# A change to a kernel

A Trainium2 kernel in raw Bass. Each change is traced through the code before it is run; then its result is given, and at the end why.

## The inputs

From the reference program:

~~~python
D_MODEL = 1024
BATCH = 1
SEQ = 256
DEPTH = 2
HEAD_DIM = 64
N_DIFF_HEADS = 4
DIFF_V_DIM = 2 * HEAD_DIM
DIFF_QK = N_DIFF_HEADS * 2 * HEAD_DIM
DIFF_WIDTH = N_DIFF_HEADS * DIFF_V_DIM
N_FOX_HEADS = 8
FOX_WIDTH = N_FOX_HEADS * HEAD_DIM
N_BUCKETS = 32
MAX_DISTANCE = 128
Q_BLOCK = 128
N_KEYS = 128
N_EXPERTS = N_KEYS * N_KEYS
PEER_HEADS = 8
PEER_TOPK = 16
PEER_QDIM = 256
PEER_HALF = PEER_QDIM // 2
TOKEN_BLOCK = 128
EPS = 1e-6
IN_SIZES = (DIFF_QK, DIFF_QK, DIFF_WIDTH, FOX_WIDTH, FOX_WIDTH, FOX_WIDTH, N_FOX_HEADS, D_MODEL, D_MODEL)
IN_WIDTH = sum(IN_SIZES)
N_META = 16
BLOCK = 128
MLA_HEADS = 4
Q_LORA = 256
KV_LORA = 256
QK_NOPE = 128
QK_ROPE = 64
QK_HEAD = QK_NOPE + QK_ROPE
V_HEAD = 128
MLA_WIDTH = MLA_HEADS * V_HEAD
RET_HEADS = 4
RET_HEAD = 128
RET_WIDTH = RET_HEADS * RET_HEAD
MIX_WIDTH = MLA_WIDTH + RET_WIDTH
IN_SIZES_2 = (Q_LORA, KV_LORA, QK_ROPE, RET_WIDTH, RET_WIDTH, RET_WIDTH, RET_WIDTH)
N_IN = sum(IN_SIZES_2)
ROPE_BASE = 10000.0
def setup_inputs(seed=0):
    out = dict(first_inputs(seed))
    for name, value in second_inputs(seed + 1).items():
        if name != "x":
            out[name + "_2"] = value
    return out
def setup_inputs(seed=0):
    import zlib
    import numpy as np
    out = dict(_drawn_inputs(seed))
    spreads = {}
    factors = {'norm2_g': 4.837,
     'q_a_norm_g_2': 6.656,
     'kv_a_norm_g_2': 2.85,
     'q_norm_g_2': 6.089,
     'k_norm_g_2': 6.881,
     'mla_out_norm_g_2': 3.222,
     'ret_norm_g_2': 5.749,
     'ret_norm_b_2': 5.63,
     'ffn_norm_g_2': 3.385}
    for name, (base, spread) in spreads.items():
        noise = np.random.default_rng([zlib.crc32(name.encode()), seed]).standard_normal(out[name].shape)
        drawn = base * np.exp(spread * noise) if base else spread * noise
        out[name] = __import__('jax').numpy.asarray(drawn.astype(out[name].dtype))
    for name, factor in factors.items():
        out[name] = (out[name] * factor).astype(out[name].dtype)
    return out
~~~

## The kernel

This version passes the check below. Parts that the changes do not touch are left out, as marked.

~~~python
import math
from contextlib import ExitStack
import numpy as np
import concourse.bass as bass
from concourse import mybir
ALU = mybir.AluOpType
ACT = mybir.ActivationFunctionType
AX = mybir.AxisListType
F32 = mybir.dt.float32
U32 = mybir.dt.uint32
P = 128
D = 1024
KC = D // P
SEQ = 256
META = 16
T2 = SEQ + META
# ... lines 17 to 36 left out
TILE = 4096
RING = 3
TILES1 = 18
# ... lines 40 to 47 left out
C1_N1, C1_N2, C1_SUB, C1_LAM, C1_BF, C1_LI, C1_FF, C1_KEY = 0, 8, 16, 17, 273, 274, 276, 340
NC1 = 596
C2_N1, C2_N2, C2_QA, C2_KVA, C2_QG, C2_KG, C2_MO, C2_RG, C2_RB, C2_KPE = 0, 8, 16, 18, 20, 22, 24, 28, 32, 36
NC2 = C2_KPE + KC * 64
K_ID, K_FLIP, K_MASK, K_IOTA, K_OH = 0, 128, 256, 512, 562
# ... lines 53 to 71 left out
def place1(n):
    if n in EARLY1:
        return RING + EARLY1.index(n)
    return n % RING if n < TILES1 else n % 2
# ... lines 76 to 152 left out
        at = units[1].index((1, f"dn{k}"))
# ... lines 154 to 161 left out
TILE_COLS2 = [TILE] * 5 + [3584] + [TILE] * 13 + [FC * P] * 8
# ... lines 163 to 170 left out
def last_order():
# ... lines 172 to 174 left out
    out, done, at = [], 0, 0.0
    for v, c in zip(beside, share):
        at += c
        while done < round(at / sum(share) * pieces):
            out.append("rows")
            done += 1
        out.append(v)
    for c in range(KC):
        if c < 2:
            out.append("rows")
        if c in EARLY:
            out.append(2)
        out.append(1)
    return out + [2] * (STEPS2 - len(EARLY)) + [3] * STEPS2
def program(nc, x_in, meta_in, ws, c1_in, c2_in, fin_g, rel, k1_in, k2_in, euv, out):
    with ExitStack() as ctx:
        def sem(name):
            return ctx.enter_context(nc.semaphore(name))
# ... lines 193 to 215 left out
        wring = sb("wring", [P, 2, TILE])
        xT = sb("xT", [P, KC, T2])
        fing = sb("fing", [P, KC])
        kst = sb("kst", [P, K_OH])
        ones = sb("ones", [P, 1])
        eps = sb("eps", [P, 4])
        ident = kst[:, K_ID:K_ID + P]
        flip = kst[:, K_FLIP:K_FLIP + P]
        mask = kst[:, K_MASK:K_MASK + 2 * P]
        iota = kst[:, K_IOTA:K_IOTA + CAND]
        zeros = eps[:, 2:3].to_broadcast([P, 512])
        with ExitStack() as first:
            sb = region(first, "first")
            cols = sb("cols", [P, NC1])
# ... lines 230 to 237 left out
            dqT, fqT, mgT = qm[:, 0:4, :], qm[:, 4:8, :], qm
            dkT, fkT = sb("dkT", [P, 4, SEQ]), sb("fkT", [P, 4, SEQ])
            dv, fv = sb("dv", [P, 2, 512]), sb("fv", [P, 2, 512])
            ydT, yfT = sb("ydT", [P, 4, P]), sb("yfT", [P, 4, P])
            logit_exp = sb("logit_exp", [P, 4, SEQ])
            nl, ex = logit_exp[:, 0:2, :], logit_exp[:, 2:4, :]
            foT = logit_exp[:, :, :].rearrange("p a n -> p (a n)").rearrange("p (c t) -> p c t", c=KC)
            raw = foT
            prob = sb("prob", [P, 4, SEQ])
            pr, pt = prob[:, 0:2, :], prob[:, 2:4, :]
            fox = prob[0:FH, :, :].rearrange("p a n -> p (a n)")[:, 0:5 * P].rearrange("p (a n) -> p a n", a=5)
            foxc = sb("foxc", [FH, SEQ])
# ... lines 250 to 262 left out
        vm, rvm = ([sb(f"{n}m_{l}", [META, 512]) for l in range(DEPTH)] for n in ("v", "rv"))
# ... lines 264 to 287 left out
        msoft = sb("msoft", [META, 3, MH * META])
        mcol = sb("mcol", [META, 4, MH])
        if used["first"] > used["second"]:
            sb("spare", [P, used["first"] - used["second"]])
        cosR, sinR = (k2st[:, c:c + T2] for c in (K2_CR, K2_SR))
        cosM, sinM = (k2st[0:64, c:c + T2] for c in (K2_CM, K2_SM))
        mask2 = k2st[:, K2_MASK:K2_MASK + T2]
# ... lines 295 to 313 left out
        with ExitStack() as late:
            sb = tensors(late)
            wlate = sb("wlate", [P, LATE, TILE])
# ... lines 317 to 319 left out
            nl1, ex1, pr1 = (sb(n, [P, 2, T2]) for n in ("nl1", "ex1", "pr1"))
# ... lines 321 to 324 left out
        ring = [wring[:, 0, :], wring[:, 1, :], w3] + early
# ... lines 326 to 331 left out
        A = {n: sem(n) for n in PER_TILE}
        B = {n: sem(n) for n in PER_UNIT}
        b_step, b_cols = sem("b_step"), sem("b_cols")
        a_step, a_lam, a_lexp, a_cols = sem("a_step"), sem("a_lam"), sem("a_lexp"), sem("a_cols")
        u_free, v_free = sem("u_free"), sem("v_free")
        gelu_done, gate_exp, e_acc = sem("gelu_done"), sem("gate_exp"), sem("e_acc")
        diag_done, e_step, e_gmax, e_idx, e_x = (sem(n) for n in (
            "diag_done", "e_step", "e_gmax", "e_idx", "e_x"))
        w_full = [sem(f"w_full{i}") for i in range(RING + len(EARLY1))]
# ... lines 341 to 346 stand in the diff
        def window_order(lead, attend, experts, layer2):
            for s in attend(0):
                yield
            e = experts()
            for k in range(lead * TURN):
                next(e)
                yield
# ... lines 354 to 372 left out
        def tokens_of(tt):
            return slice(META + tt * P, META + (tt + 1) * P)
        class Tile:
            def __init__(self, u):
                self.u, self.l, self.tt = u, u // 2, u % 2
            def at(self, name, k):
                return self.u * PER_TILE[name] + k
            def wait(self, eng, name, k):
                eng.wait_ge(A[name], self.at(name, k))
            def inc(self, ins, name):
                ins.then_inc(A[name], 1)
            def filled(self, eng, group):
                self.wait(eng, "a_pj", GA[group] + 1)
            def evacuated(self, eng, group):
                sem_, k = FREED[group]
                self.wait(eng, sem_, k)
            def bank(self, group):
                return PA[(self.u * NG + GA[group]) % 2]
        class Unit:
            def __init__(self, v):
# ... lines 393 to 396 left out
                self.main = slice(0, P) if self.t else slice(META, T0)
                self.x = slice(T0, T2) if self.t else slice(0, T0)
                self.xmain = tokens_of(self.t)
# ... lines 400 to 404 left out
            def wait(self, eng, name, k):
                eng.wait_ge(B[name], self.at(name, k))
            def inc(self, ins, name):
                ins.then_inc(B[name], 1)
                self.made[name] = self.made.get(name, 0) + 1
            def q(self, group):
                return PLACE2[self.v, group]
            def filled(self, eng, group):
                eng.wait_ge(A["a_pj"], UNITS * NG + self.q(group) + 1)
# ... lines 414 to 429 left out
        def layer2_slot(n):
            if n < DEPTH * TILES2:
                slot = place1(UNITS * TILES1 + n)
                return ring[slot], w_full[slot], 16 * loads1(slot, UNITS * TILES1 + n + 1)
# ... lines 434 to 437 left out
            slot = place1(UNITS * TILES1 + k - LATE)
            return ring[slot], w_full[slot], 16 * (loads1(slot, UNITS * TILES1 + DEPTH * TILES2) + turn)
        def layer2_taken(n):
            v, i = divmod(n, TILES2)
            return UNITS * NG + Unit(v).q(TILE_LAST2[v // DEPTH][i]) + 1
        scratch = nc.dram_tensor("bias_scratch", [DH, 384], F32, kind="Internal")
# ... lines 444 to 457 stand in the diff
            for n in range(2 * DEPTH * TILES2):
                m = n - DEPTH * TILES2
                if n < 2:
                    sp.wait_ge(A["a_pj"], (UNITS - 1) * NG + GA[LAST_GROUP[TILES1 - 2 + n]] + 1)
                elif m < 0:
                    sp.wait_ge(A["a_pj"], layer2_taken(n - 2))
                elif m < LATE:
                    sp.wait_ge(e_x, 2 * UNITS)
                else:
                    sp.wait_ge(A["a_pj"], layer2_taken(n - LATE - 2))
# ... lines 468 to 470 left out
                sp.dma_start(w[:, 0:c], ws[DEPTH * TILES1 + n // TILES2 % DEPTH * TILES2 + i, :, 0:c]).then_inc(full, 16)
            for t in range(2):
                for k in range(0, KC, KC // 2):
                    sp.wait_ge(B["b_x"], Unit(2 * t + 1).at("b_x", 4 + k + KC // 2))
                    sp.dma_start(out[:, k:k + KC // 2, t * P:(t + 1) * P], xT[:, k:k + KC // 2, tokens_of(t)]).then_inc(out_full, 16)
            sp.wait_ge(out_full, 64)
        @block.tensor
        def _(pe):
            def attend(u):
                T = Tile(u)
                l, tt = T.l, T.tt
                n = (tt + 1) * P
                kcol = cols[:, C1_KEY:C1_KEY + 256].rearrange("p (a n) -> p a n", a=2)
                wff = cols[:, C1_FF:C1_FF + KC * FH].rearrange("p (k n) -> p k n", k=KC)
                def weights(t, kcs):
                    i = u * TILES1 + t
                    pe.wait_ge(w_full[place1(i)], 16 * loads1(place1(i), i + 1))
                    return ring[place1(i)].rearrange("p (k n) -> p k n", k=kcs)
                def group(name):
                    q = u * NG + GA[name] - 2
                    if q >= 0:
                        name_, k = FREED[GROUPS_A[q % NG]]
                        pe.wait_ge(A[name_], q // NG * PER_TILE[name_] + k)
                    return T.bank(name)
                def column_sums(name, squares, after, summed):
# ... lines 496 to 501 left out
                    T.inc(m, "a_pj")
                def spread(name, at, k, r):
# ... lines 504 to 507 left out
                    T.inc(m, "a_pj")
                def features(name, w, c0, act, kcs, arriving=None):
                    b = group(name)
                    for c in range(4):
                        for k in range(kcs):
                            if c == 0 and arriving and k in arriving[1]:
                                T.wait(pe, arriving[0], arriving[1][k])
                            m = pe.matmul(b[:, c * P:(c + 1) * P], w[:, k, (c0 + c) * P:(c0 + c + 1) * P], act[:, k, :],
                                          start=k == 0, stop=k == kcs - 1)
                    T.inc(m, "a_pj")
                def tokens(name, w):
# ... lines 519 to 521 left out
                    T.inc(m, "a_pj")
                def scores(i):
                    fo = i >= 2 * DH
                    if i == 0:
                        T.evacuated(pe, "dk")
# ... lines 527 to 529 left out
                    if i == 2 * DH:
                        T.evacuated(pe, "fk")
# ... lines 532 to 535 left out
                    q, k = (fqT, fkT) if fo else (dqT, dkT)
# ... lines 537 to 551 left out
                def values(v):
                    if v == 0:
                        T.evacuated(pe, "fv")
                    T.wait(pe, "a_pt", v + 1)
                    if T.at("a_or", v) > 0:
                        T.wait(pe, "a_or", v)
                    x, c = (dv, v) if v < DH else (fv, (v - DH) // 2)
                    for t in range(tt + 1):
                        m = pe.matmul(O[:, 0:P], x[:, t, c * P:(c + 1) * P], pt[:, v % 2, t * P:(t + 1) * P],
                                      start=t == 0, stop=t == tt)
# ... lines 562 to 571 stand in the diff
                features("dk", weights(1, KC), 0, hA, KC, ("a_h", {k: k + 1 for k in range(KC)}))
                yield
                tokens("dv", weights(2, KC))
                yield
                features("fq", weights(3, KC), 0, hA, KC)
                yield
                features("fk", weights(4, KC), 0, hA, KC)
                b = group("ff")
                pe.wait_ge(a_cols, 16 * (l + 1))
                for k in range(KC):
                    m = pe.matmul(b[0:FH, 0:P], wff[:, k, :], hA[:, k, :], start=k == 0, stop=k == KC - 1)
                T.inc(m, "a_pj")
                yield
                tokens("fv", weights(5, KC))
# ... lines 586 to 592 left out
                for i in range(MAPS + 2):
                    if i < MAPS:
                        scores(i)
                        if i % 4 == 0:
                            w = weights(6 + i // 4, KC)
# ... lines 598 to 601 left out
                        if i % 4 == 3:
                            T.inc(m, "a_pj")
# ... lines 604 to 608 left out
                w = weights(10, 4)
                T.wait(pe, "a_or", DH + FH)
                features("fo0", w, 0, yfT, 4)
                column_sums("dst", [(sqA[:, h, :], h) for h in range(DH)], {0: 3}, False)
                yield
                features("fo1", w, 4, yfT, 4)
                spread("dbc", 10, DH, 2)
                yield
                w = weights(11, 4)
                features("do0", w, 0, ydT, 4, ("a_y", {0: 1}))
                features("do1", w, 4, ydT, 4)
                yield
                features("out0", weights(12, KC), 0, mgT, KC, ("a_y", {0: 2, 4: 3}))
                yield
                features("out1", weights(13, KC), 0, mgT, KC)
                yield
                def queries(t, arriving=None):
                    features(f"wq{t}", weights(14 + t, KC), 0, raw, KC, arriving)
                def key_scores(t):
# ... lines 628 to 632 left out
                    T.inc(m, "a_pj")
                queries(0, ("a_xr", {0: 3, 4: 4}))
# ... lines 635 to 639 left out
                for hf in range(2):
                    b = group(f"hn{hf}")
                    for c in range(4):
                        m = pe.transpose(b[:, c * P:(c + 1) * P], raw[:, 4 * hf + c, :], ident)
                    T.inc(m, "a_pj")
# ... lines 645 to 654 left out
            def experts():
                for q in range(UNITS * GROUPS_TILE):
# ... lines 657 to 665 left out
                    if g == 0 and PE_ROWS[q]:
                        if u:
                            pe.wait_ge(e_x, 2 * u)
# ... lines 669 to 687 left out
            def layer2(v):
# ... lines 689 to 692 left out
                def weights(i, kcs, width=TILE):
                    w, full, n = layer2_slot(v * TILES2 + i)
                    pe.wait_ge(full, n)
                    return w[:, 0:width].rearrange("p (k n) -> p k n", k=kcs)
                def group(name):
                    q = U.q(name) - RING2
                    if q >= 0:
                        w, before = ORDER2[q]
                        Unit(w).evacuated(pe, before)
                    elif q == -RING2:
                        Tile(UNITS - 1).evacuated(pe, GROUPS_A[NG - 1])
                    elif q == 2 - RING2:
                        pe.wait_ge(e_x, 2 * (UNITS - 1))
                    return U.bank(name)
                def done(m):
                    m.then_inc(A["a_pj"], 1)
# ... lines 709 to 721 left out
                def key_spread(b, at):
                    for i in range(2):
                        if not t:
                            pe.matmul(b[:, i * T:i * T + META], stb[:, at + 4 + i:at + 5 + i].to_broadcast([P, P]), ident[:, 0:META],
# ... lines 726 to 737 left out
                def features(name, w, cs, act, kcs, m=P, arriving=None):
                    b = group(name)
                    for i, c in enumerate(cs):
                        for k in range(kcs):
                            if i == 0 and arriving and k in arriving[1]:
                                U.wait(pe, arriving[0], arriving[1][k])
                            x = pe.matmul(b[0:m, i * T:(i + 1) * T], w[:, k, c:c + m], act[:, k, 0:T], start=k == 0,
                                          stop=k == kcs - 1)
                    done(x)
# ... lines 747 to 765 left out
                def meta_scores():
# ... lines 767 to 769 left out
                    for h in range(MH):
                        o = b[0:META, h * META:(h + 1) * META]
                        pe.matmul(o, qn[:, h, 0:META], kn[:, h, 0:META], start=True, stop=False)
                        m = pe.matmul(o, qr[:, h, 0:META], kr[:, h, 0:META], start=False, stop=True)
# ... lines 774 to 907 left out
                features("kpe", cols2[:, C2_KPE:C2_KPE + KC * 64].rearrange("p (k n) -> p k n", k=KC), (0,), hB, KC, 64)
                yield
                w = weights(1, 1, 3584)
# ... lines 911 to 913 left out
                features("qnA", wq, (0, P), cq, 2)
                features("qnB", wq, (2 * P, 3 * P), cq, 2)
# ... lines 916 to 925 left out
                features("qrA", wq, (512, 576), cq, 2, 64)
                features("qrB", wq, (640, 704), cq, 2, 64)
                yield
                features("knA", wkv, (0, P), cq[:, 2:4, :], 2)
                features("knB", wkv, (2 * P, 3 * P), cq[:, 2:4, :], 2)
                yield
                tokens("v", wkv, 512, cq[:, 2:4, :], 2, main, P)
                if not t:
                    tokens("vm", wkv, 512, cq[:, 2:4, :], 2, slice(0, META), META)
                w = weights(2, KC)
# ... lines 936 to 954 left out
                if v == DEPTH:
                    pe.wait_ge(e_x, 2 * UNITS)
# ... lines 957 to 963 left out
                w = weights(3, KC)
                features("rkA", w, (0, P), hB, KC)
# ... lines 966 to 971 left out
                features("rkB", w, (2 * P, 3 * P), hB, KC)
# ... lines 973 to 975 left out
                w = weights(4, KC)
# ... lines 977 to 980 left out
                if not t:
                    tokens("rvm", w, 0, hB, KC, slice(0, META), META)
                w = weights(5, KC)
                features("rgA", w, (0, P), hB, KC)
# ... lines 985 to 994 left out
                features("rgB", w, (2 * P, 3 * P), hB, KC)
# ... lines 996 to 1014 left out
                w = weights(6, KC)
# ... lines 1016 to 1033 left out
                if not t:
                    features("outA", w, (0, P), yT, KC, P, ("b_y", {k: k + 1 for k in range(KC)}))
                    features("outB", w, (2 * P, 3 * P), yT, KC)
                yield
                w = weights(7, KC)
                features("outC", w, (0, P), yT, KC)
                features("outD", w, (2 * P, 3 * P), yT, KC)
                yield
                raw = "b_xr", {k: k + 1 for k in range(KC)}
                w = weights(8, KC)
                features("g0", w, (0, P), xr, KC, P, raw)
                column_sums("st2", both(hB, None), 2)
                yield
                features("u0", w, (2 * P, 3 * P), xr, KC)
# ... lines 1048 to 1050 left out
                for j in range(1, FC // 2):
                    w = weights(8 + j, KC)
                    features(f"g{j}", w, (0, P), hB, KC, P, ("b_h", {k: KC + k + 1 for k in range(KC)}) if j == 1 else None)
                    features(f"u{j}", w, (2 * P, 3 * P), hB, KC)
                    yield
                for c in range(KC):
                    w = weights(8 + FC // 2 + c, FC, FC * P)
                    first = ("b_act", {k: k // 2 + 1 for k in range(FC)}) if c == 0 else None
                    features(f"dn{c}", w, (0,), actT, FC, P, first)
# ... lines 1060 to 1067 left out
        def _(act):
            def attend(u):
                T = Tile(u)
                l, tt = T.l, T.tt
                n = (tt + 1) * P
                tx, own = tokens_of(tt), slice(tt * P, (tt + 1) * P)
                def out(name, dst, scale=1.0):
                    T.filled(act, name)
                    src = T.bank(name)[:]
                    if len(dst.shape) == 3:
                        src = src.rearrange("p (a n) -> p a n", a=dst.shape[1])
                    T.inc(act.activation(dst, src, ACT.Copy, scale=scale), "a_evac")
                def square(hf):
                    T.inc(act.activation(sqA[:, 4 * hf:4 * hf + 4, :], xT[:, 4 * hf:4 * hf + 4, tx], ACT.Square), "a_sq")
                def deviation(name):
                    T.filled(act, name)
                    b = T.bank(name)
                    act.activation(st[:, 1:2], b[:, 0:1], ACT.Identity, scale=1.0 / D, bias=eps[:, 0:1])
                    T.inc(act.activation(st[:, 0:1], b[:, 0:1], ACT.Sqrt, scale=1.0 / D, bias=eps[:, 0:1]), "a_evac")
                def exps(i):
# ... lines 1088 to 1090 left out
                    T.inc(act.activation(ex[:, i % 2, 0:n], nl[:, i % 2, 0:n], ACT.Exp, scale=-1.0,
# ... lines 1092 to 1099 left out
                    if v < DH:
                        i = act.activation(ydT[:, v, :], O[:, 0:P], ACT.Copy)
                    else:
                        r = slice(64 * (v % 2), 64 * (v % 2) + 64)
                        i = act.activation(yfT[r, (v - DH) // 2, :], O[r, 0:P], ACT.Copy)
                    T.inc(i, "a_or")
                if u == 0:
# ... lines 1107 to 1120 stand in the diff
                yield
                out("dv", dv[:, tt, :])
                yield
                out("fq", fqT, scale=0.125)
                yield
                out("fk", fkT[:, :, own])
                T.filled(act, "ff")
                T.inc(act.activation(fox[:, 0, :], T.bank("ff")[0:FH, 0:P], ACT.Identity, bias=cols[0:FH, C1_BF:C1_BF + 1]),
# ... lines 1129 to 1133 left out
                T.inc(act.activation(fox[:, 3, :], fox[:, 2, :], ACT.Exp, scale=-1.0), "a_misc")
# ... lines 1135 to 1139 left out
                for i in range(MAPS + 2):
                    if i < MAPS:
                        exps(i)
                        if i % 4 == 3:
                            name = f"gate{i // 4}"
                            T.filled(act, name)
                            T.inc(act.activation(gate[:, i - 3:i + 1, :].rearrange("p c t -> p (c t)"), T.bank(name)[:],
                                                 ACT.Tanh, scale=0.5), "a_evac")
# ... lines 1148 to 1155 left out
                T.inc(act.activation(st[:, 6:6 + DH], first_columns(T.bank("dst"), 0, DH, P), ACT.Sqrt, scale=1.0 / P, bias=eps[:, 0:1]),
# ... lines 1157 to 1164 left out
                def key_scores(t):
                    if u:
                        act.wait_ge(e_idx, PAIRS * (u - 1) + t + 2)
                    out(f"s{t}", keys[:, t, :], scale=st[:, 5:6])
                for hf in range(2):
                    T.wait(act, "a_x", hf + 1)
                    square(hf)
# ... lines 1172 to 1180 left out
                for hf in range(2):
                    out(f"hn{hf}", h2n[:, u % 2, hf * 512:(hf + 1) * 512], scale=st[:, 5:6])
# ... lines 1183 to 1193 left out
                if u == 1:
                    act.dma_start(cols[:, 0:NC1], c1_in[1, :, :]).then_inc(a_cols, 16)
# ... lines 1196 to 1215 left out
            def layer2(v):
# ... lines 1217 to 1220 left out
                n = T2 if t else T0
# ... lines 1222 to 1226 left out
                def copy(name, dst, src, scale=1.0):
                    U.inc(act.activation(dst, src, ACT.Copy, scale=scale), "b_evac")
                def deviation(name, k, first=False):
                    U.filled(act, name)
                    b = U.bank(name)
                    if first:
                        U.inc(act.activation(stb[:, 16:17], b[:, k * P:k * P + 1], ACT.Identity, scale=EPS / D, bias=eps[:, 3:4]), "b_m")
                        U.wait(act, "b_m", 1)
                        act.activation(stb[:, 155:156], b[:, 0:1], ACT.Identity, scale=1.0 / D, bias=stb[:, 16:17])
                        act.activation(stb[:, 152:153], b[:, 0:1], ACT.Sqrt, scale=1.0 / D, bias=stb[:, 16:17])
                    r = slice(1, k + 1) if first else slice(0, k)
                    act.activation(stb[:, 155 + r.start:155 + r.stop], first_columns(b, r.start, r.stop, P), ACT.Identity, scale=1.0 / D, bias=eps[:, 0:1])
                    U.inc(act.activation(stb[:, 152 + r.start:152 + r.stop], first_columns(b, r.start, r.stop, P), ACT.Sqrt, scale=1.0 / D, bias=eps[:, 0:1]),
                          "b_evac")
                def exps(h):
# ... lines 1242 to 1244 left out
                    U.inc(act.activation(ex[:, h % 2, 0:n], nl[:, h % 2, 0:n], ACT.Exp, scale=stb[:, 40 + h:41 + h],
# ... lines 1246 to 1257 left out
                def silu_gate(p):
                    name = f"rg{'AB'[p]}"
                    U.wait(act, "b_rg", p + 1)
                    U.inc(act.activation(sil[:, 2 * p:2 * p + 2, 0:T], (rot1 if t else rot0)[:, :, 0:T], ACT.Tanh, scale=0.5), "b_rt")
                if l == 0:
                    act.wait_ge(e_x, 2 * (3 + t))
# ... lines 1264 to 1267 left out
                for i in range(4):
                    if l:
                        Unit(v - 1).wait(act, "b_x", 4 + 2 * i + 2)
                    square(sqx[:, 2 * i:2 * i + 2, 0:T], xT[:, 2 * i:2 * i + 2, U.x])
                if l == 0:
                    for i in range(KC):
                        m = act.activation((sq2_1 if t else sq2_0)[:, i, :], xT[:, i, U.xmain], ACT.Square, scale=fing[:, i:i + 1])
                        if i % 2:
                            U.inc(m, "b_sq")
                deviation("st1", c, l == 0)
                yield
                for p in range(2):
# ... lines 1280 to 1285 left out
                    act.activation(cq[:, 2 * p, 0:T], b[:, 0, :], ACT.Copy, scale=col((C2_QA, C2_KVA)[p]))
                    copy(name, cq[:, 2 * p + 1, 0:T], b[:, 1, :], scale=col((C2_QA, C2_KVA)[p] + 1))
# ... lines 1288 to 1294 left out
                for p in range(2):
# ... lines 1296 to 1298 left out
                    copy(name, qn[:, 2 * p:2 * p + 2, 0:T], two(U.bank(name)), scale=gq[:, 0:1])
# ... lines 1300 to 1303 left out
                for s in range(c):
                    act.activation(stb[:, 18 + s:19 + s], b[:, (c + s) * P:(c + s) * P + 1], ACT.Sqrt, scale=1.0 / 256, bias=stb[:, 172 + s:173 + s])
                    m = act.activation(stb[:, 16 + s:17 + s], b[:, s * P:s * P + 1], ACT.Identity, scale=EPS / 256, bias=stb[:, 174 + s:175 + s])
                U.inc(m, "b_evac")
                for p in range(2):
# ... lines 1309 to 1311 left out
                    copy(name, qr[:, 2 * p:2 * p + 2, 0:T], two(U.bank(name), 64), scale=gq[0:64, 1:2])
# ... lines 1313 to 1321 left out
                copy("v", v1[:] if t else v0[l][:], U.bank("v")[:], scale=stb[:, 20:21])
                if not t:
                    U.filled(act, "vm")
                    copy("vm", vm[l][:], U.bank("vm")[0:META, :], scale=stb[0:META, 21:22])
# ... lines 1326 to 1328 left out
                for s in range(c):
                    act.activation(stb[:, 24 + 4 * s:28 + 4 * s], first_columns(b, 4 * s, 4 * s + 4, wide(9 * c)), ACT.Sqrt, scale=1.0 / QKH,
# ... lines 1331 to 1333 left out
                U.inc(act.activation(stb[:, 66:66 + 4 * c], stb[:, 58:58 + 4 * c], ACT.Sqrt, scale=1.0 / QKH, bias=eps[:, 0:1]),
# ... lines 1335 to 1342 left out
                if not t:
                    U.wait(act, "b_t", 1)
                    U.inc(act.activation(msoft[:, 0, :], PT[0:META, 0:MH * META], ACT.Copy), "b_pt")
# ... lines 1346 to 1371 left out
                U.inc(act.activation(stb[:, 90:90 + 4 * c], first_columns(U.bank("sm"), 0, 4 * c, wide(4 * c)), ACT.Sqrt, scale=1.0 / P, bias=eps[:, 0:1]),
# ... lines 1373 to 1377 left out
                for s in range(c):
                    m = act.activation(stb[:, 106 + 4 * s:110 + 4 * s], first_columns(U.bank("sr"), 4 * s, 4 * s + 4, wide(4 * c)), ACT.Sqrt, scale=1.0 / P,
# ... lines 1380 to 1383 left out
                for i in range(4):
                    U.wait(act, "b_x", i + 1)
                    square(hB[:, 2 * i:2 * i + 2, 0:T], xT[:, 2 * i:2 * i + 2, U.x])
# ... lines 1387 to 1394 left out
                U.inc(act.activation(gt[:, 0, :, 0:T], gs[:, :, 0:T], ACT.Tanh, scale=0.5), "b_gt")
                yield
                for j in range(1, FC // 2):
# ... lines 1398 to 1400 left out
                    U.inc(act.activation(gt[:, j % 2, :, 0:T], two(U.bank(f"g{j}")), ACT.Tanh, scale=0.5), "b_gt")
                    if j == 1 and v < 2 * DEPTH - 1:
                        U.wait(act, "b_h", 2 * KC)
                        act.dma_start(cols2[:, 0:NC2], c2_in[UNITS2[v + 1][1], :, :]).then_inc(b_cols, 16)
                    yield
                for i in range(KC):
                    yield
# ... lines 1408 to 1414 stand in the diff
                pass
        @block.vector
        def _(dve):
            tt_ = dve.tensor_tensor
            stt = dve.scalar_tensor_tensor
            settled = {"a": 0, "b": 0, "e": 0}
            def step(ins):
# ... lines 1422 to 1430 left out
            def attend(u):
                T = Tile(u)
                l, tt = T.l, T.tt
                n = (tt + 1) * P
                tx, own = tokens_of(tt), slice(tt * P, (tt + 1) * P)
                keyed = slice(P, 2 * P) if tt == 0 else slice(0, 2 * P)
                flat = lambda v: v.rearrange("p c t -> p (c t)")
                def root(group):
                    T.evacuated(dve, group)
                    step(dve.reciprocal(st[:, 2:3], st[:, 0:1]))
                    settle()
                    step(stt(st[:, 3:4], st[:, 1:2], -0.5, st[:, 2:3], ALU.mult, ALU.mult))
                    settle()
                    step(tt_(st[:, 4:5], st[:, 3:4], st[:, 2:3], ALU.mult))
                    settle()
                    T.inc(stt(st[:, 5:6], st[:, 4:5], 1.5, st[:, 2:3], ALU.add, ALU.mult), "a_r")
                def norm(group, gain):
                    T.filled(dve, group)
                    for c in range(KC):
                        T.inc(stt(hA[:, c, :], xT[:, c, tx], cols[:, gain + c:gain + c + 1], T.bank(group)[:, 0:P],
                                  ALU.mult, ALU.mult), "a_h")
                def gained(gain, hf):
                    gains = cols[:, gain + 4 * hf:gain + 4 * hf + 4].unsqueeze(2).to_broadcast([P, 4, P])
                    T.inc(tt_(raw[:, 4 * hf:4 * hf + 4, :], xT[:, 4 * hf:4 * hf + 4, tx], gains, ALU.mult), "a_xr")
                def logits(i):
# ... lines 1456 to 1459 left out
                    T.inc(dve.tensor_tensor_reduce(out=nl[:, i % 2, 0:n], in0=S[i % 2][:, 0:n], in1=b, scale=-1.0,
                                                   scalar=BIG, op0=ALU.add, op1=ALU.min,
                                                   accum_out=nmax[:, i % 2, 0:1]), "a_sr")
                def probs(i):
# ... lines 1464 to 1467 left out
                    if i < 2 * DH and i % 2:
                        step(dve.tensor_scalar(erec[:, p, 0:1], erec[:, p, 0:1], lam[:, 5:6], None, ALU.mult))
                        settle()
                        m = stt(pr[:, v % 2, 0:n], ex[:, p, 0:n], erec[:, p, 0:1], pr[:, v % 2, 0:n], ALU.mult, ALU.add)
                    else:
                        if v >= 2:
# ... lines 1474 to 1479 stand in the diff
                        o = C1_LAM + 128 * a
                        m = dve.tensor_tensor_reduce(out=junk[:, 64 * a:64 * a + 64], in0=cols[:, o:o + 64],
# ... lines 1482 to 1496 stand in the diff
                T.evacuated(dve, "dq")
                T.inc(tt_(dqT, dqT, T.bank("bc1")[:, 0:P].unsqueeze(1).to_broadcast([P, 4, P]), ALU.mult), "a_h")
                yield
                yield
                yield
                yield
# ... lines 1503 to 1506 left out
                if tt == 0:
# ... lines 1508 to 1510 left out
                    tt_(lam[:, 5:6], lam[:, 4:5], cols[:, C1_LI:C1_LI + 1], ALU.subtract)
                    step(tt_(lam[:, 6:7], cols[:, C1_SUB:C1_SUB + 1], cols[:, C1_LI + 1:C1_LI + 2], ALU.mult))
                T.wait(dve, "a_misc", 2)
                step(tt_(fox[:, 4, :], fox[:, 1, :], fox[:, 4, :], ALU.subtract))
                settle()
                T.inc(dve.tensor_tensor_scan(foxc[:, own], eps[0:FH, 1:2].to_broadcast([FH, P]), fox[:, 4, :],
# ... lines 1517 to 1523 stand in the diff
                        f = S[h // 2][:, 256 * (h % 2):256 * (h % 2) + 256]
                        m = tt_(bias[:, h, :], f, mask, ALU.add)
                    m.then_inc(setup_dve, 1)
                    dve.wait_ge(setup_dve, 1)
                yield
                for i in range(MAPS + 2):
# ... lines 1530 to 1545 left out
                for hf in range(2):
                    c = slice(4 * hf, 4 * hf + 4)
                    T.filled(dve, f"do{hf}")
                    T.inc(stt(flat(mgT[:, c, :]), flat(gate[:, c, :]), 1.0, T.bank(f"do{hf}")[:], ALU.add, ALU.mult), "a_do")
                    T.wait(dve, "a_do", hf + 1)
                    T.inc(tt_(mgT[:, c, :], mgT[:, c, :], foT[:, c, :], ALU.add), "a_y")
                yield
                for hf in range(2):
                    x = xT[:, 4 * hf:4 * hf + 4, tx]
                    T.filled(dve, f"out{hf}")
                    T.inc(stt(x, T.bank(f"out{hf}")[:].rearrange("p (c t) -> p c t", c=4), 0.5, x, ALU.mult, ALU.add), "a_x")
                    T.wait(dve, "a_x", hf + 1)
                    gained(C1_N2, hf)
                    yield
                yield
                root("st2")
# ... lines 1562 to 1588 left out
            def best_keys(k, h0=0, h1=2):
                u, t = divmod(k, PAIRS)
                Tile(u).evacuated(dve, f"s{t}")
# ... lines 1592 to 1640 left out
            def expert_sum(u):
                dve.wait_ge(v_free, pe_rows((u + 1) * GROUPS_TILE) + u + 1)
                for hf in range(2):
                    x = xT[:, 4 * hf:4 * hf + 4, tokens_of(u % 2)]
                    total = (S if u == UNITS - 1 else EA)[hf]
                    tt_(x, x, total[:].rearrange("p (c t) -> p c t", c=4), ALU.add).then_inc(e_x, 1)
            def sum_rows(q, first, last):
                for i in range(PE_ROWS[q], GB)[first:last]:
# ... lines 1649 to 1652 left out
                    if n == summed_rows(q // GROUPS_TILE * GROUPS_TILE):
                        if q:
                            dve.wait_ge(e_x, 2 * (q // GROUPS_TILE))
# ... lines 1656 to 1659 left out
            def experts():
                for q in range(TURNS_E * GROUPS):
                    k, g = divmod(q, GROUPS)
                    u = k // PAIRS
                    if q % GROUPS_TILE == 0:
                        Tile(u).evacuated(dve, "hn1")
# ... lines 1666 to 1669 left out
                    for i in range(GB):
# ... lines 1671 to 1673 left out
                        dve.tensor_tensor_reduce(out=r, in0=r, in1=h2n[:, u % 2, :],
                                                 scale=1.0, scalar=0.0, op0=ALU.mult, op1=ALU.add,
# ... lines 1676 to 1710 left out
            def layer2(v):
# ... lines 1712 to 1715 left out
                n = T2 if t else T0
# ... lines 1717 to 1725 left out
                def root(group, k):
                    U.evacuated(dve, group)
                    r, m, a, b = (stb[:, i:i + k] for i in (158, 155, 161, 164))
                    bstep(dve.reciprocal(r, stb[:, 152:152 + k]))
                    bsettle()
                    bstep(stt(a, m, -0.5, r, ALU.mult, ALU.mult))
                    bsettle()
                    bstep(tt_(b, a, r, ALU.mult))
                    if group == "st1":
                        dve.tensor_scalar(stb[:, 172:172 + c], m[:, 0:c], EPS, None, ALU.mult)
                        bstep(dve.tensor_scalar(stb[:, 174:174 + c], m[:, 0:c], EPS * EPS, None, ALU.mult))
                    bsettle()
                    U.inc(stt(stb[:, 167:167 + k], b, 1.5, r, ALU.add, ALU.mult), "b_r")
# ... lines 1739 to 1741 left out
                def gained(W, i):
                    W.inc(dve.tensor_scalar(hB[:, i, 0:T], xT[:, i, U.x], col(C2_N1 + i), None, ALU.mult), "b_h")
# ... lines 1744 to 1837 left out
                if l == 0:
                    dve.wait_ge(b_cols, 16 * (v + 1))
                    dve.wait_ge(e_x, 2 * (3 + t))
# ... lines 1841 to 1925 left out
                if not t:
                    centered("rvm", rvm[l][:], META, 2)
# ... lines 1928 to 1962 left out
                for i in range(4):
                    name = f"out{'ABCD'[i]}"
                    U.filled(dve, name)
                    x = xT[:, 2 * i:2 * i + 2, U.x]
                    U.inc(tt_(x, x, two(U.bank(name)), ALU.add), "b_x")
                    U.wait(dve, "b_x", i + 1)
                    for k in (2 * i, 2 * i + 1):
                        U.inc(dve.tensor_scalar(xr[:, k, 0:T], xT[:, k, U.x], col(C2_N2 + k), None, ALU.mult), "b_xr")
# ... lines 1971 to 1979 left out
                root("st2", c)
# ... lines 1981 to 2006 left out
                for i in range(KC):
                    U.filled(dve, f"dn{i}")
                    x = xT[:, i, U.x]
                    U.inc(stt(x, U.bank(f"dn{i}")[:, 0:T], 0.5, x, ALU.mult, ALU.add), "b_x")
                    if l == 0 and i:
# ... lines 2012 to 2014 left out
                        gained(Unit(v + 1), i - 1)
                        if i == KC - 1:
                            U.wait(dve, "b_x", 4 + KC)
                            gained(Unit(v + 1), i)
# ... lines 2019 to 2029 left out
        def _(pool):
# ... lines 2031 to 2037 left out
            for n in range(UNITS * SLOTS):
# ... lines 2039 to 2045 left out
                if ROWS <= n < ROWS + MORE:
                    pool.wait_ge(A["a_pj"], GA[LAST_GROUP[EARLY1[0] - 1]] + 1)
                elif ROWS - 2 * len(EARLY1) <= n < ROWS:
                    tile = EARLY1[(n - ROWS) // 2 + len(EARLY1)]
                    pool.wait_ge(A["a_pj"], GA[LAST_GROUP[tile]] + 1)
# ... lines 2051 to 2056 left out
def chunks(w, n):
    k = w.shape[0] // P
    return w.reshape(k, P, w.shape[1] // n, n).transpose(2, 1, 0, 3).reshape(w.shape[1] // n, P, k * n)
def padded(t):
    out = np.zeros(t.shape[:-1] + (TILE,), t.dtype)
    out[..., :t.shape[-1]] = t
    return out
def column(v, rows=P):
    return v.reshape(-1, rows).T
def layout_stream(a):
    tiles = []
    for l in range(DEPTH):
# ... lines 2069 to 2075 stand in the diff
        tiles.append(chunks(a["w_out"][l], 512))
        tiles.append(chunks(a["w_query"][l], 512))
    for l in range(DEPTH):
        w = a["w_in_2"][l]
        tiles.append(chunks(w[:, 0:512], 512))
        tiles.append(chunks(w[:, 576:2624], 512))
        q = a["w_q_b_2"][l].reshape(256, MH, QKH)
        q = np.concatenate([q[:, :, :P].reshape(256, -1), q[:, :, P:].reshape(256, -1)], axis=1)
        kv = a["w_kv_b_2"][l].reshape(256, MH, 2 * P)
        kv = np.concatenate([kv[:, :, :P].reshape(256, -1), kv[:, :, P:].reshape(256, -1)], axis=1)
        tiles.append(padded(np.concatenate([chunks(q, 768), chunks(kv, 1024)], axis=2)))
        tiles.append(chunks(a["w_out_2"][l], 512))
        gu = a["w_gate_up_2"][l].reshape(D, 2, DFF // 256, 256).transpose(0, 2, 1, 3).reshape(D, 2 * DFF)
        tiles.append(chunks(gu, 512))
        tiles.append(padded(chunks(a["w_down_2"][l], P)))
    return np.concatenate(tiles, axis=0)
def layout_cols1(a):
    out = np.zeros((DEPTH, P, NC1), np.float32)
    for l in range(DEPTH):
        o = out[l]
        o[:, C1_N1:C1_N1 + 8] = column(a["norm1_g"][l])
        o[:, C1_N2:C1_N2 + 8] = column(a["norm2_g"][l])
        o[:, C1_SUB] = a["diff_subln_g"][l]
        o[:, C1_LAM:C1_LAM + 256] = a["diff_lambda"][l].reshape(1, 256)
# ... lines 2100 to 2103 left out
        o[:, C1_FF:C1_FF + 64] = a["w_in"][l][:, 3072:3080].reshape(KC, P, FH).transpose(1, 0, 2).reshape(P, 64)
        o[:, C1_KEY:C1_KEY + 256] = a["sub_keys"][l].transpose(2, 0, 1).reshape(P, 256)
    return out
def layout_cols2(a):
    out = np.zeros((DEPTH, P, NC2), np.float32)
    for l in range(DEPTH):
        o = out[l]
        for at, name in ((C2_N1, "attn_norm_g_2"), (C2_N2, "ffn_norm_g_2"), (C2_QA, "q_a_norm_g_2"),
                         (C2_KVA, "kv_a_norm_g_2"), (C2_MO, "mla_out_norm_g_2"), (C2_RG, "ret_norm_g_2"),
                         (C2_RB, "ret_norm_b_2")):
            c = column(a[name][l])
            o[:, at:at + c.shape[1]] = c
        for at, name in ((C2_QG, "q_norm_g_2"), (C2_KG, "k_norm_g_2")):
            o[:, at] = a[name][l][:P]
            o[:64, at + 1] = a[name][l][P:]
        o[:, C2_KPE:] = a["w_in_2"][l][:, 512:576].reshape(KC, P, 64).transpose(1, 0, 2).reshape(P, KC * 64)
    return out
def constants1():
# ... lines 2122 to 2134 left out
    k[:BUCKETS, K_OH:K_OH + 384] = bucket[None, :] == np.arange(BUCKETS)[:, None]
    return k
def constants2():
    k = np.zeros((P, NK2), np.float32)
    p = np.arange(P)
    for h in range(RH):
        lg = math.log(1.0 - 2.0 ** (-5.0 - h))
        diff = np.arange(T2)[None, :] - p[:, None]
        k[:, K2_D + T2 * h:K2_D + T2 * (h + 1)] = np.where(diff >= 0, np.exp(np.maximum(diff, 0) * lg), 0.0) * P ** -0.5
    pos = np.arange(T2, dtype=np.float32)
    for dim, c, s in ((128, K2_CR, K2_SR), (64, K2_CM, K2_SM)):
        inv = (np.float32(10000.0) ** (-np.arange(0, dim, 2, dtype=np.float32) / dim)).astype(np.float32)
        ang = (pos[None, :] * inv[:, None]).astype(np.float32)
        k[:dim, c:c + T2] = np.concatenate([np.cos(ang), np.cos(ang)])
        k[:dim, s:s + T2] = np.concatenate([np.sin(ang), -np.sin(ang)])
    k[:, K2_MASK:K2_MASK + T2] = np.where((T0 + p)[:, None] >= np.arange(T2)[None, :], 0.0, NEG)
    return k
def kernel(**inputs):
    import concourse.bacc as bacc
# ... lines 2154 to 2160 stand in the diff
        "cols2": layout_cols2(a),
        "final_g": column(a["final_norm_g"]),
        "rel_bias": a["rel_bias"],
        "const1": constants1(),
        "const2": constants2(),
        "experts": np.concatenate([a["expert_u"], a["expert_v"]], axis=2),
    }
    nc = bacc.Bacc("TRN2", target_bir_lowering=False, num_devices=1, dynamic_dma_scratch_size=4096)
    arrays, args = {}, []
    for name, v in feed.items():
        v = np.ascontiguousarray(v)
        arrays[f"in_{name}"] = v
        args.append(nc.dram_tensor(f"in_{name}", v.shape, mybir.dt.from_np(v.dtype), kind="ExternalInput").ap())
    args.append(nc.dram_tensor("out_x", (P, KC, SEQ), F32, kind="ExternalOutput").ap())
# ... lines 2175 to 2177 left out
    return np.ascontiguousarray(got.transpose(2, 1, 0).reshape(1, SEQ, D))
~~~

## The check

Each version is built for the chip and then run in the instruction-level simulator with its race detector on. The run must end, and the outputs must be finite and agree with the reference within bounds. A version can fail by a data race, a semaphore race, a deadlock, NaN or inf, wrong values, a read of memory that it has not written, or a refusal by the build. The simulator fills memory that was never written with NaN and refuses most reads of bytes that still belong to an earlier tile. The race detector takes semaphore waits and drains, with what follows from them, as order. Queue order serves between TensorE's matmuls and transposes, except in the row-tile case below; on another engine it does not order a compute instruction's write after an earlier compute instruction's read, whatever the distance. It also counts as data races, when nothing orders them, two engines on one PSUM bank and 32-partition quadrant, reads included; two matmuls from different row tiles of one tiling mode into one bank and quadrant; and two Pool instructions in which different Q7 cores both read or both write the same 16 partitions, the cores being counted from each operand's start partition. A wait on an engine's compute instruction covers its earlier compute instructions. Most reads of SBUF or PSUM bytes last written under another tensor's name are refused, padding included.

## Change 1, to the kernel above

~~~diff
--- before.py
+++ after.py
@@ -341,6 +341,7 @@
         late_full = [sem(f"late_full{i}") for i in range(LATE)]
         row_full = [sem(f"row_full{i}") for i in range(ROWS + MORE)]
         x_full, const_full, meta_full, const2_full = (sem(n) for n in ("x_full", "const_full", "meta_full", "const2_full"))
+        gain_full, first_full, kst_full, x1_full = (sem(n) for n in ("gain_full", "first_full", "kst_full", "x1_full"))
         memset_done, setup_dve = sem("memset_done"), sem("setup_dve")
         setup_pe, setup_act = sem("setup_pe"), sem("setup_act")
         scratch_out, scratch_in, out_full = sem("scratch_out"), sem("scratch_in"), sem("out_full")
@@ -444,14 +445,20 @@
         block = ctx.enter_context(nc.Block())
         @block.sync
         def _(sp):
-            sp.dma_start(xT[:, :, META:T2], x_in).then_inc(x_full, 16)
-            sp.dma_start(cols[:, 0:NC1], c1_in[0, :, :]).then_inc(a_cols, 16)
+            sp.dma_start(xT[:, :, tokens_of(0)], x_in[:, 0, :, :]).then_inc(x_full, 16)
+            sp.dma_start(cols[:, 0:C1_LAM], c1_in[0, :, 0:C1_LAM]).then_inc(gain_full, 16)
+            sp.dma_start(ring[0][:, 0:TILE // 2], ws[0, :, 0:TILE // 2]).then_inc(first_full, 16)
             for n in range(UNITS * TILES1):
                 if before1(n) is not None:
                     u, t = divmod(before1(n), TILES1)
                     sp.wait_ge(A["a_pj"], u * NG + GA[LAST_GROUP[t]] + 1)
-                sp.dma_start(ring[place1(n)], ws[n // (2 * TILES1) * TILES1 + n % TILES1, :, :])\
+                at = 0 if n else TILE // 2
+                sp.dma_start(ring[place1(n)][:, at:TILE], ws[n // (2 * TILES1) * TILES1 + n % TILES1, :, at:TILE])\
                   .then_inc(w_full[place1(n)], 16)
+                if n == 0:
+                    sp.dma_start(cols[:, C1_LAM:NC1], c1_in[0, :, C1_LAM:NC1]).then_inc(a_cols, 16)
+                if n == 1:
+                    sp.dma_start(xT[:, :, tokens_of(1)], x_in[:, 1, :, :]).then_inc(x1_full, 16)
                 if n == 8:
                     sp.dma_start(xT[:, :, 0:META], meta_in).then_inc(meta_full, 16)
                     sp.dma_start(fing[:], fin_g).then_inc(meta_full, 16)
@@ -562,10 +569,25 @@
                     T.inc(m, "a_o")
                 column_sums("st1", [(sqA[:, c, :], 0) for c in range(KC)], {0: 1, 4: 2}, True)
                 yield
+                b = group("dq")
                 if u == 0:
-                    pe.wait_ge(const_full, 48)
+                    pe.wait_ge(first_full, 16)
+                    w = ring[0].rearrange("p (a k n) -> p a k n", a=2, k=KC)
+                else:
+                    w = weights(0, 2 * KC).rearrange("p (a k) n -> p a k n", a=2)
+                for c in range(4):
+                    if u == 0 and c == 2:
+                        weights(0, 2 * KC)
+                    for k in range(KC):
+                        if c == 0 and k % 4 == 0:
+                            T.wait(pe, "a_xr", 1 + k // 4)
+                        m = pe.matmul(b[:, c * P:(c + 1) * P], w[:, c // 2, k, c % 2 * P:(c % 2 + 1) * P], raw[:, k, :],
+                                      start=k == 0, stop=k == KC - 1)
+                T.inc(m, "a_pj")
+                if u == 0:
+                    pe.wait_ge(const_full, 32)
                     pe.matmul(PT[0:DH, 0:384], relb[:], onehot, start=True, stop=True).then_inc(setup_pe, 1)
-                features("dq", weights(0, KC), 0, raw, KC, ("a_xr", {0: 1, 4: 2}))
+                    pe.wait_ge(kst_full, 16)
                 yield
                 spread("bc1", 5, 1, 1)
                 yield
@@ -1107,14 +1129,18 @@
                     act.wait_ge(x_full, 16)
                 if u >= 2:
                     act.wait_ge(e_x, 2 * (u - 1))
+                if u == 1:
+                    act.wait_ge(x1_full, 16)
                 square(0)
                 square(1)
+                if u == 0:
+                    act.dma_start(kst[:], k1_in[:, 0:K_OH]).then_inc(kst_full, 16)
                 deviation("st1")
+                yield
+                out("dq", dqT, scale=0.125)
                 if u == 0:
                     act.wait_ge(setup_pe, 1)
                     act.activation(gvec, PT[0:DH, 0:384], ACT.Copy).then_inc(setup_act, 1)
-                yield
-                out("dq", dqT, scale=0.125)
                 yield
                 yield
                 out("dk", dkT[:, :, own])
@@ -1408,7 +1434,6 @@
                 U.check(["b_evac", "b_m", "b_bc", "b_sq", "b_sk", "b_e", "b_pt", "b_or", "b_rt", "b_gt", "b_me"])
             act.dma_start(onehot, k1_in[0:BUCKETS, K_OH:NK1]).then_inc(const_full, 16)
             act.dma_start(relb[:], rel).then_inc(const_full, 16)
-            act.dma_start(kst[:], k1_in[:, 0:K_OH]).then_inc(const_full, 16)
             act.wait_ge(memset_done, 1)
             act.activation(st[:, 15:16], eps[:, 0:1], ACT.Sqrt)
             for _ in window_order(1, attend, experts, layer2):
@@ -1474,6 +1499,19 @@
                             T.wait(dve, "a_t", v - 1)
                         m = dve.tensor_scalar(pr[:, v % 2, 0:n], ex[:, p, 0:n], erec[:, p, 0:1], None, ALU.mult)
                     T.inc(m, "a_p")
+                if u == 0:
+                    dve.wait_ge(gain_full, 16)
+                    dve.wait_ge(x_full, 16)
+                else:
+                    if u == 1:
+                        dve.wait_ge(x1_full, 16)
+                    dve.wait_ge(a_cols, 16 * (l + 1))
+                    Tile(u - 1).filled(dve, "wq3")
+                if u >= 2:
+                    dve.wait_ge(e_x, 2 * (u - 1))
+                for hf in range(2):
+                    gained(C1_N1, hf)
+                root("st1")
                 if tt == 0:
                     dve.wait_ge(a_cols, 16 * (l + 1))
                     for a in range(2):
@@ -1482,15 +1520,6 @@
                                                      in1=cols[:, o + 64:o + 128], scale=1.0, scalar=0.0, op0=ALU.mult,
                                                      op1=ALU.add, accum_out=lam[:, a:a + 1])
                     m.then_inc(a_lam, 1)
-                if u == 0:
-                    dve.wait_ge(x_full, 16)
-                else:
-                    Tile(u - 1).filled(dve, "wq3")
-                if u >= 2:
-                    dve.wait_ge(e_x, 2 * (u - 1))
-                for hf in range(2):
-                    gained(C1_N1, hf)
-                root("st1")
                 yield
                 yield
                 norm("bc1", C1_N1)
@@ -1517,7 +1546,7 @@
                                              foxc[:, P - 1:P] if tt else 0.0, ALU.mult, ALU.add), "a_c")
                 yield
                 if u == 0:
-                    dve.wait_ge(const_full, 48)
+                    dve.wait_ge(kst_full, 16)
                     dve.tensor_scalar(nsel[:], kst[0:FH, K_ID:K_ID + FH], -1.0, None, ALU.mult)
                     dve.wait_ge(setup_pe, 2)
                     for h in range(DH):
@@ -2069,7 +2098,8 @@
         w = a["w_in"][l]
         cut = np.cumsum([512, 512, 512, 512, 512, 512, FH])
         dq, dk, dv_, fq, fk, fv_, ff, gates_ = np.split(w, cut, axis=1)
-        for x in (dq, dk, dv_, fq, fk, fv_, gates_):
+        tiles.append(chunks(dq, 256).transpose(1, 0, 2).reshape(1, P, TILE))
+        for x in (dk, dv_, fq, fk, fv_, gates_):
             tiles.append(chunks(x, 512))
         tiles.append(chunks(a["w_fox_o"][l], 1024))
         tiles.append(chunks(a["w_diff_o"][l], 1024))
@@ -2154,7 +2184,7 @@
     from concourse.bass_utils import run_bass_kernel_spmd
     a = {k: np.asarray(v) for k, v in inputs.items()}
     feed = {
-        "x": a["x"][0].T.reshape(KC, P, SEQ).transpose(1, 0, 2),
+        "x": a["x"][0].T.reshape(KC, P, 2, P).transpose(1, 2, 0, 3),
         "meta": a["meta_tokens_2"].T.reshape(KC, P, META).transpose(1, 0, 2),
         "weights": layout_stream(a),
         "cols1": layout_cols1(a),
~~~

### Trace

1. Hunks in order.
 - Four semaphores are added: `gain_full`, `first_full`, `kst_full`, `x1_full`.
 - SP: the x load splits into two token halves, `cols` splits at column 17, weight tile 0 splits at column 2048, and the last part of `cols` and the second x half move into the loop.
 - PE: dq is written out with a two-half weight layout. The `relb` matmul into `PT` moves after dq, `const_full` drops to 32, and a `kst_full` wait follows.
 - ACT: an `x1_full` wait at u=1, the `kst` DMA moves after the squares, and the `gvec` copy moves after `out("dq", ...)`. The old `kst` DMA is removed.
 - DVE: `gained`/`root` move ahead of the lambda products, with new waits. The `nsel` wait becomes `kst_full`.
 - Host: dq layout and x layout.

2. Host x. `reshape(KC, P, 2, P).transpose(1, 2, 0, 3)` gives [128, 2, 8, 128], so `x_in[:, 0, :, :]` is [128, 8, 128]. The destination `xT[:, :, tokens_of(0)]` is columns 16 to 144 of each of 8 chunks, the same shape. Half 1 is columns 144 to 272. Element (p, t, k, j) is feature 128k+p of token 128t+j, which is what `xT` holds.

3. Host dq. `chunks(dq, 256)` gives [2, 128, 2048], each row ordered (k, n) with n=256. `transpose(1, 0, 2).reshape(1, P, TILE)` makes the row (a, k, n). PE views it as `"p (a k n) -> p a k n"`, and `weights(0, 2 * KC)` gives [128, 16, 256] split to (2, 8, 256), the same order. For c=3 it takes a=1, columns 128 to 256, so dq columns 384 to 512. c=0 takes columns 0 to 128. The tile count per layer stays the same, since one tile is still appended for dq. Values agree.

4. Can tile 0 be read before it lands? At u=0, c=0 and 1 read a=0, bytes of columns 0 to 2047, after `pe.wait_ge(first_full, 16)`. At c=2 `weights(0, 2 * KC)` waits on `w_full` for the load that `at = TILE // 2` made. That slot still gets one increment of 16 for n=0, so the values of `loads1` hold. Does `place1(0)` equal 0, as the literal `ring[0]` needs? It does unless 0 is in `EARLY1`, whose definition is left out; Pool indexes `LAST_GROUP[EARLY1[0] - 1]`, which takes a tile before the first early one, so 0 is not among them. At n=3 or later, a reload of slot 0 waits on `a_pj` from the tile's last group, and PE waited for both halves before that increment. At u=1, n=18, `at` is 0 and the whole tile arrives under `w_full`.

5. The `a_xr` waits: k=0 gives 1, k=4 gives 2, at c=0 only; later c are behind them on PE. `gained(C1_N1, hf)` supplies 1 and 2, and the out0 phase uses 3 and 4. `b = group("dq")` is called once, as `features` did, and one `a_pj` follows, so the group count is unchanged.

6. Does the move of `relb` close a cycle at u=0? DVE `gained` needs `gain_full` and `x_full`, the first two DMAs. ACT squares need `x_full`; then it issues the `kst` DMA and does `deviation("st1")`, which needs the PE sums of the squares. PE dq needs `a_xr` and the two weight halves, none of which is behind a wait on SP. Then PE needs `const_full` 32, from two DMAs issued at the head of ACT, and `kst_full`, whose DMA precedes `deviation`. ACT runs `out("dq")`, then waits `setup_pe` 1, which PE gives without needing ACT's `gvec`. No cycle stands in the printed lines.

7. Does anything read `kst` before `kst_full`? The `relb` matmul reads `relb[:]` and `onehot`, both under `const_full`, whose total is now exactly 32. Uses of `ident` and `flip` on PE come after its new wait; the st1 sums preceded the old 48 wait too. DVE's `nsel` and `mask` reads follow its own `kst_full` wait. A hidden wait for 48 elsewhere would hang, but none is printed.

8. `PT` and `gvec`. The matmul writes `PT[0:DH, 0:384]`, one bank, and ACT reads it after `setup_pe`. The next printed use of `PT` needs the attention probabilities, which need ACT's exponentials, later on ACT's in-order stream than `gvec`; a wait on them covers it. What `gvec` shares its bytes with is left out. No consumer of it on SP is printed before x1 and the tile-0 loads, so the later `gvec` cannot hold those back.

9. Gains and `cols`. At u=0 DVE waits `gain_full` before `cols[:, 0:17]`; norm 1, norm 2 and C1_SUB readers are DVE and come later. Columns 17 to 595 carry `a_cols` 16. DVE lambda waits for 16, PE for `wff` too, and ACT's `C1_BF` read is behind `T.filled(act, "ff")`, which PE gives after its own `a_cols` wait. At u=1 the added DVE wait is for 16; at u=2 for 32, before layer-1 gains are read.
 Can the wait for 16 at u=1 be met by the other increment? The layer-1 DMA is issued at u=1 on ACT after `T.wait(act, "a_x", hf + 1)`, which needs DVE's later work of u=1. So the first DMA alone meets it.
 At u=2 the 32 comes from ACT's attend(1), the same dependency as the old tt==0 wait.

10. Moved lambda block. `lam[:, 0:2]` is written after `root`; its `a_lam` increment remains, and ACT uses that. At u=0 the block only waits for `a_cols`, issued right after tile 0. At u=2 the earlier readers are ordered through the preceding tile's work. `junk` is written at columns 0 to 127, and nothing printed in `root` or `gained` touches it. `root` settles its own steps and ends in an `a_r` increment, so moving the reduces outside it removes no order it needs.

11. Second x half. It is read first at u=1: ACT waits `x1_full` before `square(0)`, DVE before `gained`. The u=0 reads use columns 16 to 143 only. Later ACT and DVE reads sit behind these waits, and u=3 reuses the half after `e_x`.

12. The yields on PE, ACT and DVE keep their number, so the interleaving is unchanged. New DMA operands are plain SBUF/DRAM copies. The full semaphore total cannot be formed; four more is a small growth.

13. The riskiest new access is the half-tile read by dq at c=2, closed by `weights(0, 2 * KC)`. The next is the second x half, closed by `x1_full` on both readers. No fault was found; residual risk lies in unseen waits on `const_full` and in what shares bytes with `gvec` or `junk`. The forecast is a pass.

Verdict before the run: it passes the check (chance of passing: 86 in 100).

### Result

The version passed the check. It also gave the right result on a Trainium2 chip.

## Why change 1 passed

A near version failed with a semaphore race:

~~~text
SemaphoreRace: Activation (I-10755) waits for semaphore $199 x_full >= 16, which can be met by SP (I-52) (incremented it to 16) and also by SP (I-58) (incremented it to 32): on hardware the wait may pass after either.
~~~

From that version to this one:

~~~diff
--- before.py
+++ after.py
@@ -342,5 +342,5 @@
         row_full = [sem(f"row_full{i}") for i in range(ROWS + MORE)]
         x_full, const_full, meta_full, const2_full = (sem(n) for n in ("x_full", "const_full", "meta_full", "const2_full"))
-        gain_full, first_full, kst_full = sem("gain_full"), sem("first_full"), sem("kst_full")
+        gain_full, first_full, kst_full, x1_full = (sem(n) for n in ("gain_full", "first_full", "kst_full", "x1_full"))
         memset_done, setup_dve = sem("memset_done"), sem("setup_dve")
         setup_pe, setup_act = sem("setup_pe"), sem("setup_act")
@@ -459,5 +459,5 @@
                     sp.dma_start(cols[:, C1_LAM:NC1], c1_in[0, :, C1_LAM:NC1]).then_inc(a_cols, 16)
                 if n == 1:
-                    sp.dma_start(xT[:, :, tokens_of(1)], x_in[:, 1, :, :]).then_inc(x_full, 16)
+                    sp.dma_start(xT[:, :, tokens_of(1)], x_in[:, 1, :, :]).then_inc(x1_full, 16)
                 if n == 8:
                     sp.dma_start(xT[:, :, 0:META], meta_in).then_inc(meta_full, 16)
@@ -1131,5 +1131,5 @@
                     act.wait_ge(e_x, 2 * (u - 1))
                 if u == 1:
-                    act.wait_ge(x_full, 32)
+                    act.wait_ge(x1_full, 16)
                 square(0)
                 square(1)
@@ -1505,5 +1505,5 @@
                 else:
                     if u == 1:
-                        dve.wait_ge(x_full, 32)
+                        dve.wait_ge(x1_full, 16)
                     dve.wait_ge(a_cols, 16 * (l + 1))
                     Tile(u - 1).filled(dve, "wq3")
~~~

The easiest place to break is the split of x into two loads. SP queues the first half at the start and the second at `if n == 1`. No printed line puts the second behind the first reader's `act.wait_ge(x_full, 16)` or behind the first half's completion.

The near version counted both on `x_full`, and its message says that an Activation wait for 16 can be met by SP I-52 (to 16) and by SP I-58 (to 32). Likely I-52 is the first half and I-58 the load that the diff moves to `x1_full`. The rule is in the message, and the Trainium skill's DMA page agrees: two DMAs in flight on one semaphore can fill a count before the first has fully landed. Both let a wait pass without proving its own bytes arrived; the page reports stale data on trn2 from such sharing. The near version has no chip run.

Here `.then_inc(x1_full, 16)` gives the second half its own semaphore, and both u=1 readers wait on it: `act.wait_ge(x1_full, 16)` and `dve.wait_ge(x1_full, 16)`. `x_full` has one printed increment, so 16 means the first half. The other early pieces, `gain_full`, `first_full` and `kst_full`, also have their own semaphores. `a_cols` is still shared, but its second load is issued on ACT behind u=1 work.

The trace in hindsight. Step 11 decided it, by finding `x1_full` in front of both u=1 readers, but it never asked why `x_full` could not count both halves. Step 9 put exactly that question to `a_cols` and closed it correctly.

Step 5 is false in "the out0 phase uses 3 and 4": PE waits for those in `queries(0, ("a_xr", {0: 3, 4: 4}))`, and DVE makes them after out0 and out1, one each.

Steps 4 (`EARLY1`), 7 (other `const_full` waits), 8 (`PT` and `gvec` users) and 10 (the ACT user of `a_lam`) rested on left-out lines. The pass settles those doubts for the checker, and the right chip result agrees.

To carry over. When one DMA load is split into pieces that can be in flight together, check that each piece waited for separately has its own semaphore, or that its issue is ordered behind the wait for the earlier piece or behind that piece's completion.
